# A change to a kernel

A Trainium2 kernel in Tile. Each change is traced through the code before it is run; then its result is given, and at the end why.

## The inputs

From the reference program:

~~~python
D_MODEL = 1024
BATCH = 1
SEQ = 256
DEPTH = 2
N_META = 16
CHUNK = 128
PAD = CHUNK
ROPE_THETA = 10000.0
EPS = 1e-6
LB_FLOOR = 1e-30
RET_HEADS = 4
RET_DK = 128
RET_DV = 256
HG_HEADS = 8
HG_DK = 128
HG_DV = 128
DA_HEADS = 8
DA_DH = 64
DA_DV = 2 * DA_DH
N_BRANCH = 3
BRANCH_WIDTH = 1024
D_FF = 2816
CONV_W = 3
Q_BLOCK = 128
MASK_VALUE = -1e30
RET_QK_W = RET_HEADS * RET_DK
RET_V_W = RET_HEADS * RET_DV
HG_K_W = HG_HEADS * HG_DK
HG_V_W = HG_HEADS * HG_DV
DA_QK_W = DA_HEADS * 2 * DA_DH
DA_V_W = DA_HEADS * DA_DV
IN_SPLITS = (RET_QK_W, RET_QK_W, RET_V_W, RET_V_W, HG_K_W, HG_K_W, HG_V_W, HG_V_W, DA_QK_W, DA_QK_W, DA_V_W, N_BRANCH * D_MODEL)
IN_WIDTH = sum(IN_SPLITS)
F32 = jnp.float32
kernel_name = 'hybrid_retention_hgrn2_diffattn_block'
_drawn_inputs = setup_inputs
def setup_inputs(seed: int = 0) -> dict:
    key = jax.random.key(seed)
    ks = jax.random.split(key, 16)
    def nrm(k, shape, scale):
        return jax.random.normal(k, shape, F32) * scale
    return {
        'x': nrm(ks[0], (BATCH, SEQ, D_MODEL), 1.0),
        'meta': nrm(ks[1], (N_META, D_MODEL), 1.0),
        'norm_mix_g': 1.0 + nrm(ks[2], (DEPTH, D_MODEL), 0.02),
        'w_in': nrm(ks[3], (DEPTH, D_MODEL, IN_WIDTH), D_MODEL ** -0.5),
        'w_branch': nrm(ks[4], (DEPTH, N_BRANCH, BRANCH_WIDTH, D_MODEL), BRANCH_WIDTH ** -0.5),
        'w_out': nrm(ks[5], (DEPTH, D_MODEL, D_MODEL), D_MODEL ** -0.5),
        'hg_lb': nrm(ks[6], (DEPTH, HG_K_W), 0.1),
        'da_lambda': nrm(ks[7], (DEPTH, 4, DA_DH), 0.1),
        'da_subln_g': 1.0 + nrm(ks[8], (DEPTH, DA_DV), 0.02),
        'norm_ffn_g': 1.0 + nrm(ks[9], (DEPTH, D_MODEL), 0.02),
        'w_ffn_in': nrm(ks[10], (DEPTH, D_MODEL, 2 * D_FF), D_MODEL ** -0.5),
        'ffn_conv_w': nrm(ks[11], (DEPTH, CONV_W, 2 * D_FF), CONV_W ** -0.5),
        'ffn_conv_b': nrm(ks[12], (DEPTH, 2 * D_FF), 0.01),
        'w_ffn_out': nrm(ks[13], (DEPTH, D_FF, D_MODEL), D_FF ** -0.5),
        'norm_final_g': 1.0 + nrm(ks[14], (D_MODEL,), 0.02),
    }
def setup_inputs(seed=0):
    import zlib
    import numpy as np
    out = dict(_drawn_inputs(seed))
    spreads = {}
    factors = {'da_subln_g': 4.753,
     'norm_ffn_g': 2.723,
     'ffn_conv_b': 5.683,
     'norm_final_g': 8.311,
     'hg_lb': 8.0}
    for name, (base, spread) in spreads.items():
        noise = np.random.default_rng([zlib.crc32(name.encode()), seed]).standard_normal(out[name].shape)
        drawn = base * np.exp(spread * noise) if base else spread * noise
        out[name] = __import__('jax').numpy.asarray(drawn.astype(out[name].dtype))
    for name, factor in factors.items():
        out[name] = (out[name] * factor).astype(out[name].dtype)
    return out
~~~

## The kernel

This version passes the check below. Parts that the changes do not touch are left out, as marked.

~~~python
import bisect
import heapq
import math
from contextlib import ExitStack
import numpy as np
import concourse.bass as bass
import concourse.tile as tile
from concourse import mybir
from concourse.bass_isa import ReduceOp
F32 = mybir.dt.float32
F32R = mybir.dt.float32r
U8 = mybir.dt.uint8
U16 = mybir.dt.uint16
AF = mybir.ActivationFunctionType
ALU = mybir.AluOpType
PSUM = bass.MemoryType.PSUM
ADD, SUB, MUL = ALU.add, ALU.subtract, ALU.mult
P = 128
DEPTH = 2
META = 16
SEQ = 256
T = META + SEQ
D = 1024
KD = D // P
FF = 2816
FK = FF // P
EPS = 1e-6
THETA = 10000.0
RET_HEADS, RET_DK = 4, 128
DA_DH = 64
MASKED = -1e30
LEVELS = (64, 32, 16, 8, 4, 2, 1)
TAIL = T - 2 * P
BANK = 512
CHUNK_TILES = 8
SLOTS = 14
RAWS, ROUNDED = 7, 5
LEAD = 6.0
MARGIN = 12.0
EARLY = 12.0
DEFER = 4
WARM = 11
MARKS = "+!*"
LATE = 3
ASIDE, LATER = 8, 6.0
AROUND = FK - 2
HOLD, PULL = 3.0, 8.0
SAFE = 1.0
SURE = 0.3
URGENT = 3
BASE = {"rq": 0, "rk": 4, "rv": 8, "rg": 16, "hq": 24, "hf": 32, "hi": 40, "hg": 48,
        "dq": 56, "dk": 64, "dv": 72, "m0": 80, "m1": 88, "m2": 96}
def _pairs(name, lo, hi):
    return [(name, j) for j in range(lo, hi)]
ORDER = (
# ... lines 56 to 74 left out
def _ktiles(name):
    return FK if name == "fo" else KD
def _ks(name):
    ks = list(range(_ktiles(name)))
    if name in BASE or name == "fi":
        return ks
    blocks = [ks[i : i + 4][::-1] for i in range(0, len(ks), 4)]
    if name == "wo":
        blocks[-1] = [5, 4, 7, 6]
    return sum(blocks, [])
# ... lines 85 to 106 left out
STREAM = sum(2 * _ktiles(n) for n, _ in ORDER if n[0] not in MARKS)
T0 = META - 2
FULL = ("rk", "rv", "hf", "hi", "dk", "dv")
def _moving(x, t0=0):
    return x.rearrange("p (two t) -> p t two", two=2)[:, t0 // 2 :, :]
def _stored(x, t0=0):
    if len(x.shape) == 2:
        return x.rearrange("p (two t) -> p two t", two=2)[:, :, t0 // 2 :]
    return x.rearrange("p a (two t) -> p a two t", two=2)[:, :, :, t0 // 2 :]
def _in_order(x):
    if len(x.shape) == 2:
        return x.rearrange("p (t two) -> p two t", two=2)
    return x.rearrange("p a (t two) -> p a two t", two=2)
def _took(columns):
    return max(0.1117, columns / 2400 + 0.0025)
def _rope_perm(d):
    out = []
    for q in range(d // 32):
        out += list(range(16 * q, 16 * q + 16))
        out += list(range(d // 2 + 16 * q, d // 2 + 16 * q + 16))
    return np.array(out)
def _columns(name, tile_):
    c = np.arange(tile_ * P, (tile_ + 1) * P)
    if name in ("rq", "rk"):
        return c[_rope_perm(128)]
    if name in ("dq", "dk"):
        p = _rope_perm(64)
        return c[np.concatenate([p, 64 + p])]
    return c
# ... lines 136 to 158 left out
def _rope_tables(d, reps):
    f = np.float32
    inv = f(THETA) ** (-np.arange(0, d, 2, dtype=f) / f(d))
    ang = np.arange(T, dtype=f)[None, :] * inv[:, None].astype(f)
    cos, sin = np.cos(ang).astype(f), np.sin(ang).astype(f)
    perm = _rope_perm(d)
    c = np.concatenate([cos, cos])[perm]
    s = np.concatenate([-sin, sin])[perm]
    return np.tile(c, (reps, 1)), np.tile(s, (reps, 1))
C_COS_R, C_SIN_R, C_COS_D, C_SIN_D, C_MASK, C_IDENT, C_OWN, C_DECT, C_FIRST, C_SUM, C_MAP, C_END = \
    np.cumsum([0, T, T, T, T, T, P, P, P, 4 * META, 4 * META, 2]).tolist()
def _constants():
# ... lines 171 to 178 left out
    def decay(keys, queries):
        gap = (queries[None, :] - keys[:, None]).astype(f)
        d = np.exp(lg[None, :, None] * np.maximum(gap, 0)[:, None, :]) * f(RET_DK ** -0.5)
        return np.where(gap[:, None, :] >= 0, d, 0).astype(f)
# ... lines 183 to 188 left out
    hd, m, q = k[:, None] // (2 * META), k[:, None] // META % 2, k[:, None] % META
    to, key = k[None, : 4 * META] // META, k[None, : 4 * META] % META
# ... lines 191 to 193 left out
    def level(s, keys, queries):
        q, key = np.arange(queries)[None, :], np.arange(keys)[:, None]
        return ((key // (2 * s) == q // s) & (key % (2 * s) < s)).astype(f)
    def odd(keys, queries):
        return (np.arange(keys)[:, None] == 2 * np.arange(queries)[None, :] + 1).astype(f)
    def even(keys, queries):
        return (np.arange(keys)[:, None] == np.arange(queries)[None, :] // 2 * 2).astype(f)
    lev = np.zeros((P, 2 * 64 + 192), f)
    block = [level(s, 32, 16) for s in LEVELS[2:6]] + [odd(32, 16), even(32, 32)]
    lev[:, :112] = np.tile(np.concatenate(block, axis=1), (4, 1))
# ... lines 204 to 206 left out
S_GM, S_GF, S_LB, S_SUB, S_CW, S_CB, S_END = np.cumsum(
    [0, DEPTH * KD, DEPTH * KD, DEPTH * 8, DEPTH, DEPTH * 3 * 2 * FK, DEPTH * 2 * FK]).tolist()
L_LAM, L_END = 5 * 64, 5 * 64 + DEPTH * 4 * DA_DH
def _small(norm_mix_g, norm_ffn_g, hg_lb, da_subln_g, ffn_conv_w, ffn_conv_b):
    def feat(a):
        a = a.reshape(-1, a.shape[-1] // P, P)
        return a.transpose(2, 0, 1).reshape(P, -1)
    parts = [feat(norm_mix_g), feat(norm_ffn_g), feat(hg_lb), feat(da_subln_g),
             feat(ffn_conv_w), feat(ffn_conv_b)]
    return np.ascontiguousarray(np.concatenate(parts, axis=1))
# ... lines 217 to 231 left out
    def __init__(self, engine, run, cost, key, func):
        self.engine, self.run, self.cost, self.key, self.func = engine, run, cost, key, func
        self.tiles, self.need, self.after, self.then, self.ready, self.fed, self.due = set(), 0, [], [], 0.0, 0.0, math.inf
class _Plan:
    LAG = {"pe": 0.20, "act": 0.13, "dve": 0.12, "pool": 0.15, "sp": 2.0}
    SAME = {"pe": 0.0, "act": 0.13, "dve": 0.12, "pool": 0.1, "sp": 0.0}
    FREE = 0.05
    SHARE = 0.35
    RELOAD = 8.0
    SWITCH = 1.3
    SETS = {AF.Exp: "le", AF.Ln: "le", AF.Silu: "silu", AF.Sigmoid: "sigmoid"}
    def __init__(self, tc):
        self.tc, self.nc = tc, tc.nc
        self.ops, self.seen, self.tag, self.room, self.same = [], {}, {}, {}, {}
        self.key = 0.0
        self.group = None
        self.psum = set()
        self.main = []
    def tile(self, pool, shape, dtype, tag, bufs, name):
        t = pool.tile(shape, dtype, tag=tag, name=name, bufs=bufs)
        n = t.tensor.name
        self.seen[n] = []
        if tag in ("main", "bank", "acc"):
            self.psum.add(n)
        self.tag[n] = tag
        self.room[tag] = bufs
        return t
    def own(self, *aps):
        name = aps[0].tensor.name
        self.seen[name] = []
        for ap in aps:
            self.same[ap.tensor.name] = name
    def _span(self, ap):
        step = ap.ap[0][0]
        lo = ap.offset % step
        hi = lo + 1 + sum((n - 1) * abs(s) for s, n in ap.ap[1:])
        if ap.tensor.name in self.psum:
            lo, hi = lo // BANK * BANK, -(-hi // BANK) * BANK
        if ap.dtype == U16:
            lo, hi = lo / 2, hi / 2
        return self.same.get(ap.tensor.name, ap.tensor.name), lo, hi
# ... lines 273 to 299 left out
    def hold(self, *tiles):
        for t in tiles:
            self.ops[-1].tiles.add(t.tensor.name)
    def queue(self, first, last):
        first.need += 1
        last.then.append(first)
    def in_turn(self, ops):
        taken, last = {}, {}
        for op in ops:
            for n in sorted(op.tiles):
                tag = self.tag[n]
                if n in taken:
                    self.queue(op, taken[n])
                    continue
                taken[n] = op
                if last.get(tag, op) is not op:
                    self.queue(op, last[tag])
                last[tag] = op
    def spread(self, ops, a, b):
        total = sum(o.cost + 0.25 for o in ops)
        at = 0.0
        for o in ops:
            o.key = a + (b - a) * at / total
            at += o.cost + 0.25
    def order(self):
# ... lines 325 to 334 left out
        held, out = set(), []
        engines = {"pe": 0.0, "act": 0.0, "dve": 0.0, "pool": 0.0, "sp": 0.0}
        later = {e: [] for e in engines}
        now = {e: [] for e in engines}
# ... lines 339 to 342 left out
        def push(op):
            nonlocal count
            count += 1
            heapq.heappush(later[op.engine], (op.ready, count, op))
# ... lines 347 to 349 left out
        def start(op, t):
            want = {}
            for n in op.tiles:
                if n not in held:
                    want[self.tag[n]] = want.get(self.tag[n], 0) + 1
            op.room = 0.0
            for tag, k in want.items():
                if len(free[tag]) < k:
                    return None
                op.room = max(op.room, sorted(free[tag])[k - 1])
            return max(t, op.room)
        def rank(op, t):
            if op.engine == "pe" and op not in mains:
                if max(op.fed, op.room) + SAFE > t:
                    return math.inf
                return op.key - PULL if beside and op.fed + SURE <= t else op.key + HOLD
            if op.due - reached < URGENT:
                return op.due - 1000.0
            late = 8.0 if op.func in self.SETS and self.SETS[op.func] != tables else 0.0
            return op.key + late
# ... lines 370 to 372 left out
        while len(out) < todo:
# ... lines 374 to 412 left out
            if e == "pool" and op.func is not None:
                if op.func != code:
                    code, t = op.func, max(t, engines[e] + self.RELOAD)
                engines["dve"] += self.SHARE * max(0.0, min(engines["dve"], t + cost) - t)
                sums.append((t, t + cost))
            if e == "dve":
                cost += self.SHARE * sum(max(0.0, min(b, t + cost) - max(a, t)) for a, b in sums[-2:])
            engines[e] = t + cost
# ... lines 421 to 443 left out
    def issue(self):
        order = [None] + self.order()
        with self.tc.manual_schedule():
            for op in order:
                if op is None:
                    self.nc.scalar.preload_act_table_set("natural_log_exp_and_others")
                else:
                    op.run()
class _Engine:
    def __init__(self, plan, engine, name, fixed, each):
        self.plan, self.engine, self.name, self.fixed, self.each = plan, engine, name, fixed, each
    def __getattr__(self, method):
        f = getattr(self.engine, method)
        def call(*args, **kw):
# ... lines 458 to 485 left out
            elif method == "dma_start":
                cost = self.fixed + self.each * n * outs[0].shape[0] + (0.7 if kw.get("transpose") else 0.0)
            self.plan.add(self.name, lambda: f(*args, **kw), cost, outs, ins, kind)
        return call
class _Weights:
    def __init__(self, plan, w, act, dve, sp):
        self.plan, self.w = plan, w
        self.act, self.dve, self.sp = act, dve, sp
        self.used = 0
        nc, size = plan.nc, 4 * CHUNK_TILES * P
        nc.alloc_sbuf_tensor("weights", [P, (RAWS + ROUNDED) * CHUNK_TILES * P], F32)
        base = nc.sbuf_base - (RAWS + ROUNDED) * size
        def place(name, i, dt):
            t = nc.alloc_sbuf_tensor_at(name, [P, CHUNK_TILES * P], dt, offset=base + i * size)
            return t.ap()
# ... lines 501 to 507 left out
    def next(self):
        c, i = divmod(self.used, CHUNK_TILES)
        self.used += 1
        if i == 0:
# ... lines 512 to 515 left out
            for p in range(pieces):
# ... lines 517 to 519 left out
                self.act.activation(hi[:, cols], raw[:, cols], AF.Copy)
                self.dve.tensor_tensor(out=lo[:, cols], in0=raw[:, cols], in1=hi[:, cols].bitcast(F32), op=SUB)
                for op in self.plan.ops[-2:]:
                    op.due = due
# ... lines 524 to 526 left out
    def chunk(self):
        for _ in range(CHUNK_TILES):
            self.next()
        return self.cut
def build(tc, a, depth=DEPTH, probe=None):
    with ExitStack() as ctx:
        plan = _Plan(tc)
        _trace(ctx, tc, plan, a, depth, probe or {})
        plan.issue()
    return plan
def _trace(ctx, tc, plan, a, depth, probe):
    nc = tc.nc
    act = _Engine(plan, nc.scalar, "act", 0.105, 0.833e-3)
    dve = _Engine(plan, nc.vector, "dve", 0.065, 1.052e-3)
    pe = _Engine(plan, nc.tensor, "pe", 0.0, 4 / 2400)
    pool = _Engine(plan, nc.gpsimd, "pool", 0.04, 0.85e-3)
    sync = _Engine(plan, nc.sync, "sp", 0.06, 4 / 360e3)
    act_queue = _Engine(plan, nc.scalar, "act", 0.06, 0.0)
    weights = _Weights(plan, a["w"], act, dve, sync)
    cp = ctx.enter_context(tc.tile_pool(name="cp", bufs=1))
    sp = ctx.enter_context(tc.tile_pool(name="sp", bufs=SLOTS))
    gp = ctx.enter_context(tc.tile_pool(name="gp", bufs=3))
    tp = ctx.enter_context(tc.tile_pool(name="tp", bufs=2))
    mp = ctx.enter_context(tc.tile_pool(name="mp", bufs=2, space=PSUM))
    bp = ctx.enter_context(tc.tile_pool(name="bp", bufs=2, space=PSUM))
    serial = [0]
    def new(pool_, shape, dt, tag, bufs, name):
        serial[0] += 1
        return plan.tile(pool_, shape, dt, tag, bufs, f"{name}_{serial[0]}")
    def fixed(shape, name, dt=F32):
        return new(cp, shape, dt, name, 1, name)
    def slot(name, dt=F32):
        return new(sp, [P, 4 * T], dt, "slot", SLOTS, name)
    def slot4(name, dt=F32):
        return slot(name, dt).rearrange("p (a t) -> p a t", a=4)
    def gate_tile(name):
        return new(gp, [P, KD, T], F32, "gate", 3, name)
    def temp(cols, tag, bufs=2):
        return new(tp, [P, cols], F32, tag, bufs, tag)
    def temp2(tag, bufs=2):
        return temp(2 * T, tag, bufs).rearrange("p (a t) -> p a t", a=2)
    def bank(name):
        return new(bp, [P, 512], F32, "bank", 2, name)
    def acc_bank(name):
        return new(bp, [P, 512], F32, "acc", 2, name)
    def tt(out, x, y, op):
        dve.tensor_tensor(out=out, in0=x, in1=y, op=op)
    def stt(out, x, s, y, op0, op1):
        dve.scalar_tensor_tensor(out=out, in0=x, scalar=s, in1=y, op0=op0, op1=op1)
    def ts(out, x, s1, s2, op0, op1=ALU.bypass):
        dve.tensor_scalar(out=out, in0=x, scalar1=s1, scalar2=s2, op0=op0, op1=op1)
    def pair(t, n=2):
        return t.unsqueeze(1).to_broadcast([t.shape[0], n, t.shape[1]])
    def note(name, t):
        if name in probe:
            sync.dma_start(probe[name], t)
# ... lines 583 to 601 left out
    plan.key = 18.0 + EARLY
    dve.tensor_copy(masks, once[:, :L_LAM])
    plan.key = -5.0
    def ones(value, name):
        t = fixed([P, P], name)
        pool.memset(t, value)
        return t
# ... lines 609 to 619 left out
    def x_tile(k, folded):
        return tuple(t[:, k % 4, :] for t in xs[1 if k >= 4 else 2 if folded else 0])
# ... lines 622 to 624 left out
    def lambda_init(li):
        return 0.8 - 0.6 * math.exp(-0.3 * li)
    def parameters():
# ... lines 628 to 633 left out
        tt(sm, e[:, 0], e[:, 1], ADD)
        dve.reciprocal(sm, sm)
        tt(e, e, pair(sm), MUL)
        tt(lbp[:, 0], e[:, 0], e[:, 0], SUB)
# ... lines 638 to 644 left out
        tt(pr, lp[:, :, 0, :], lp[:, :, 1, :], MUL)
        dve.tensor_reduce(out=sl, in_=pr, axis=mybir.AxisListType.X, op=ADD)
        act.activation(sl, sl, AF.Exp)
        for li in range(DEPTH):
# ... lines 649 to 653 left out
    def rsqrt(out, ms, scale=1.0):
        act.activation(out, ms, AF.Ln, bias=eps, scale=scale)
        act.activation(out, out, AF.Exp, scale=-0.5)
    class Norm:
        def __init__(self, g, first=0, adds=dve):
            self.g, self.first, self.adds = g, first, adds
            self.acc = temp2("sum", 1)[:, :, first:]
            self.rest = None
            self.folded = False
            self.pairs = 0
        def take(self, ks):
            for k in ks:
                hi, lo = (_stored(t) for t in x_tile(k, False))
                x = _in_order(h[:, k, :])
                act.activation(hi, x, AF.Identity, scale=self.g[:, k : k + 1])
                stt(lo, x, self.g[:, k : k + 1], hi.bitcast(F32), MUL, SUB)
        def square(self, ks):
            x = h[:, ks[0] : ks[-1] + 1, self.first :]
            if ks[0] == 0:
                act.activation(self.acc, x, AF.Square)
                return
            sq = temp2("two_c", 1)[:, : len(ks), self.first :]
            act.activation(sq, x, AF.Square)
            if ks[-1] == KD - 1 and len(ks) == 1:
                self.rest = sq[:, 0, :]
            else:
                acc = self.acc[:, : len(ks), :]
                self.adds.tensor_tensor(out=acc, in0=acc, in1=sq, op=ADD)
        def mean(self):
            tt(self.acc[:, 0, :], self.acc[:, 0, :], self.acc[:, 1, :], ADD)
            if self.adds is pool:
                self.ps = bank("ms")[:, self.first : T]
                pe.matmul(self.ps, ones_d, self.acc[:, 0, :], start=True, stop=True)
        def finish(self):
            if self.rest is None:
                self.mean()
            else:
                tt(self.acc[:, 0, :], self.acc[:, 0, :], self.rest, ADD)
            if self.adds is pool:
                rsqrt(rstd[:, self.first :], self.ps)
                return
            total = self.acc[:, 1, :]
            pool.partition_all_reduce(total, self.acc[:, 0, :], P, ReduceOp.add)
            rsqrt(rstd[:, self.first :], total, 1.0 / D)
# ... lines 698 to 713 left out
    def le_set():
        silus = [op for op in plan.ops if op.func == AF.Silu]
        op = plan.add("act", None, 0.0, [], [], AF.Ln)
        for before in silus:
            plan.queue(op, before)
    clock = [0.0]
    ahead = []
    def products(xs, name, j, t0=0):
# ... lines 722 to 725 left out
        tiles = turns.pop(0)
        main = lambda: new(mp, [P, 2, 512], F32, "main", 2, "main")[:, :, t0:T]
        if name == "fi" and j < AROUND and j % 2:
            ps = {j: [bank("fi")[:, t0:T], acc_bank("fi")[:, t0:T]]}
# ... lines 730 to 743 left out
            def run(o=to[i, f], wh=wh, wl=wl, hi=hi, lo=lo, first=not begun, last=left[i, f] == 0):
                nc.tensor.matmul(o, wh, hi, start=first, stop=False)
                nc.tensor.matmul(o, wh, lo, start=False, stop=False)
                nc.tensor.matmul(o, wl, hi, start=False, stop=last)
# ... lines 748 to 754 left out
    def evacuate(out, ps):
        factor = pair(rstd[:, T - ps.shape[2] :])
        if norm.folded:
            act.activation(out, ps, AF.Copy)
        elif norm.adds is pool and norm.pairs == 1:
            act.activation(out, ps, AF.Copy)
            plan.key += 2.0
            pool.tensor_tensor(out=out, in0=out, in1=factor, op=MUL)
        else:
            tt(out, ps, factor, MUL)
    def rotate(out, ps, table):
        t0 = T - ps.shape[2]
        sh = temp2("two_c", 1)[:, :, t0:]
        dve.stream_shuffle(sh, ps, mask=[(i + 16) % 32 for i in range(32)])
        tt(out, ps, pair(const[:, 2 * table * T + t0 : (2 * table + 1) * T]), MUL)
        tt(sh, sh, pair(const[:, (2 * table + 1) * T + t0 : (2 * table + 2) * T]), MUL)
        tt(out, out, sh, ADD)
    def both_tails(t, outer=None):
        dims = [list(t.ap[0]), [P, 2]] + ([outer] if outer else []) + [[1, TAIL]]
        return bass.AP(t.tensor, t.offset + P, dims)
    def split(hi, lo, x):
        act.activation(hi, x, AF.Copy)
        tt(lo, x, hi.bitcast(F32), SUB)
    def weave(hi, lo, x, t0):
        split(_stored(hi, t0), _stored(lo, t0), _in_order(x))
    def planes(name, n):
        return new(tp, [P, 4 * T], U16, "vsrc", 4, name)[:, : 2 * n].rearrange("p (i x) -> p i x", i=2)
    def to_tokens(src, vt, e):
        apart, turned = planes("apart", 4 * P), planes("turned", 4 * P)
        halves = lambda t, i: t.bitcast(U16).rearrange("p a (x two) -> p a x two", two=2)[:, :, :, i]
        top = vt if isinstance(vt, tuple) else None
        for i in range(2):
# ... lines 787 to 802 left out
    def flip(out, x):
        t = planes("turned", 2 * P)
        apart, turned = (t[:, i].rearrange("p (i x) -> p i x", i=2) for i in range(2))
        halves = lambda t, i: t.bitcast(U16).rearrange("p (x two) -> p x two", two=2)[:, :, i]
        for i in range(2):
            act.activation(apart[:, i], halves(x, i), AF.Copy)
        for i in range(2):
            sync.dma_start(turned[:, i].rearrange("p (b x) -> p b x", x=P), apart[:, i], transpose=True)
        for i in range(2):
            act.activation(halves(out, i), turned[:, i], AF.Copy)
    def tail_tokens(tails):
        vs = temp(P, "vs", 4)
        plan.key += 1.0
        flip(vs, tails)
        return vs
    def inverse(r, sq, n):
        pool.partition_all_reduce(r, sq, P, ReduceOp.add)
        rsqrt(r, r, 1.0 / n)
    def apart_values(name):
        cut = [slot(name, F32R) for _ in range(2)]
        rest = slot(name)
        return [(x[:, :BANK], x[:, BANK : 2 * BANK], rest[:, b * BANK : (b + 1) * BANK]) for b, x in enumerate(cut)]
    def two_parts(x):
        hi, lo = (new(tp, [P, T], F32R, tag, 2, tag)[:, : x.shape[1]] for tag in ("kt", "near"))
        weave(hi, lo, x, 0)
        return _moving(hi), _moving(lo)
    def thrice(o, v, ec, hi, lo, alone=False):
        wh, wl = (t[:, ec] for t in v[:2])
        def run():
            nc.tensor.matmul(o, wh, hi, start=True, stop=False)
            nc.tensor.matmul(o, wh, lo, start=False, stop=False)
            nc.tensor.matmul(o, wl, hi, start=False, stop=alone)
        plan.add("pe", run, 3 * _took(o.shape[-1]), [o], [wh, wl, hi, lo])
    def split_blocks(name, blocks, t0):
        his, los = [], []
        for x in blocks:
            hi, lo = slot4(name + "hi", F32R), slot4(name + "lo", F32R)
            weave(hi, lo, x[:, :, t0:], t0)
            his.append(hi)
            los.append(lo)
        return lambda k: (his[k // 4][:, k % 4, :], los[k // 4][:, k % 4, :])
    for li in range(depth):
        last = li == depth - 1
# ... lines 846 to 859 left out
        def ret_tail():
            q, k = (st[n][:, :, 2 * P :].unsqueeze(1).to_broadcast([P, 2, 4, TAIL]) for n in ("rq", "rk"))
            ks = temp(P, "tw")
            twice = lambda t: t.rearrange("p (e h t) -> p e h t", e=2, h=4)
            act.activation(twice(ks), k, AF.Copy)
            s1 = bank("s1")[:, :P]
# ... lines 866 to 915 left out
            for e in range(2):
                g = gate[:, hd * 2 + e, t0:]
                tt(g, g, r[:, t0:], MUL)
        def hg_heads():
            hs = range(4)
            tail = slice(2 * P, T)
            halves = lambda t, s, end=2 * P: t[:, :, :end].rearrange("p h (n two s) -> p h n two s", two=2, s=s)
            right = lambda t, s: halves(t, s, t.shape[2])[:, :, :, 1, :]
            tokens = lambda c, t: slice(c * P + 32 * t, c * P + 32 * t + 32)
            def fill(out, mask, x):
                s = out.shape[3]
                mask = mask.rearrange("p (n s) -> p n s", s=s).unsqueeze(1).to_broadcast([P, 8, 16 // s, s])
                dve.copy_predicated(out, mask, x.rearrange("p g (n s) -> p g n s", s=s))
            def blocks(calls, outs, ins):
                def run():
                    for o, keys, x in calls:
                        nc.tensor.matmul(o, keys, x, start=True, stop=True)
                plan.add("pe", run, 0.02 * len(calls) + 0.2, outs, ins)
            class Half:
                def __init__(self, b):
                    self.b = b
                    self.k, self.q, self.total = st[f"hf{b}"], st[f"hq{b}"], st[f"he{b}"]
                def begin(self):
                    col = lambda t, hd: t[:, li, 4 * self.b + hd : 4 * self.b + hd + 1]
                    k, q, total = self.k, self.q, self.total
                    for hd in hs:
                        ts(total[:, hd, :], total[:, hd, :], col(keep, hd), col(floor, hd), MUL, ADD)
                        ts(k[:, hd, :], k[:, hd, :], col(keep, hd), None, MUL)
                    self.at = slot4("at")
                    self.kt = temp(T, "kt")[:, : 4 * 4 * TAIL].rearrange("p (l h t) -> p l h t", l=4, h=4)
                    self.qt = qt = temp(12 * TAIL, "qt")
                    self.qt1, self.qt2 = (qt[:, c : c + 64].rearrange("p (h t) -> p h t", h=4) for c in (0, 64))
                    self.qt4, self.qt8 = (qt[:, c : c + 32].rearrange("p (h t) -> p h t", h=4) for c in (128, 160))
                    self.am = temp(4 * TAIL, "am", 3)
                    self.near = temp(T, "near")[:, : 8 * 32].rearrange("p (g t) -> p g t", g=8)
                    pool.memset(self.at[:, :, :P], 0.0)
                    pool.memset(self.am, 0.0)
                    pool.memset(self.near, 0.0)
                    self.extra = slot("extra")
                    self.odd = odd = self.extra[:, : 8 * P].rearrange("p (h c t) -> p h c t", h=4, c=2)
                    act.activation(self.qt2[:, :, 8:], right(q[:, :, tail], 1)[:, :, :, 0], AF.Copy)
                    act.activation(odd[:, :, :, 64:], q[:, :, : 2 * P].rearrange("p h (c n two) -> p h c n two", c=2, two=2)[:, :, :, :, 1], AF.Copy)
                    tt(right(q, 1), right(q, 1), right(total, 1), MUL)
                    self.room, self.at0 = slot("tot"), 0
                def quarters(self, out, x):
                    return [(out[32 * t : 32 * t + 32, 2 * hd + c], self.k[:, hd, c * P + 32 * t : c * P + 32 * t + 32], x(hd, c, t))
                            for hd in hs for c in range(2) for t in range(4)]
                def calls(self, s, pl):
                    k, q, odd = self.k, self.q, self.odd
                    wide = self.wide = pl[:, 256 * self.b : 256 * self.b + 256].rearrange("p (g t) -> p g t", g=8)
                    some = self.some = pl[:, 128 * self.b : 128 * self.b + 128].rearrange("p (g t) -> p g t", g=8)
                    if s == 1:
                        return self.quarters(wide, lambda hd, c, t: q[:, hd, tokens(c, t)]), [k, q]
                    if s == 2:
                        return self.quarters(wide.rearrange("p g (two t) -> p g two t", two=2),
                                             lambda hd, c, t: odd[:, hd, c, :].rearrange("p (two t) -> p two t", two=2)[:, :, 16 * t : 16 * t + 16]), [k, odd]
                    if s < 32:
                        return self.quarters(some.rearrange("p g (n s) -> p g n s", s=s), lambda hd, c, t: right(q[:, hd : hd + 1, tokens(c, t)], s)[:, 0]), [k, q]
                    if s == 32:
                        far = self.far = some.rearrange("p (h two) t -> p h (two t)", two=2)
                        return [(far[64 * n + 32 * c : 64 * n + 32 * c + 32, hd], k[:, hd, c * P + 64 * n : c * P + 64 * n + 32],
                                 q[:, hd, c * P + 64 * n + 32 : c * P + 64 * n + 64]) for hd in hs for n in range(2) for c in range(2)], [k, q]
                    far = self.far = pl[:, : 4 * 80].rearrange("p (h t) -> p h t", h=4)
                    calls = []
                    for hd in hs:
                        keys = lambda t: k[:, hd, t : t + 32]
                        lanes = [slice(t, t + 32) for t in range(0, P, 32)]
                        calls += [(far[lanes[t], hd, :64], keys(t // 2 * P + t % 2 * 32), q[:, hd, t // 2 * P + 64 : t // 2 * P + P]) for t in range(4)]
                        calls += [(far[lanes[t], hd, 64:], keys(P + 32 * t), self.last_q[:, hd, :] if t < 2 else q[:, hd, tail]) for t in range(4)]
                    return calls, [k, q, self.last_q]
                def ahead(self, s):
                    q = self.q
                    if s == 2:
                        act.activation(self.odd[:, :, :, :64].rearrange("p h c (n s) -> p h c n s", s=2),
                                       q[:, :, : 2 * P].rearrange("p h (c n two s) -> p h c n two s", c=2, two=2, s=2)[:, :, :, :, 1, :], AF.Copy)
                    elif s == 4:
                        self.at2 = self.extra[:, 4 * TAIL : 4 * (P + 2 * TAIL)].rearrange("p (h t) -> p h t", h=4)
                        pool.memset(self.at2, 0.0)
                    elif s == 32:
                        for t in range(4):
                            here = slice(32 * t, 32 * t + 32)
                            for c, to in enumerate((self.at, self.at2)):
                                act.activation(to[here, :, here], self.near[here].rearrange("p (h c) t -> p h c t", c=2)[:, :, c, :], AF.Copy)
                    elif s == 64:
                        self.last_q = self.extra[:, : 4 * TAIL].rearrange("p (h t) -> p h t", h=4)
                        tt(self.last_q, q[:, :, tail], self.total[:, :, 3:4].to_broadcast([P, 4, TAIL]), MUL)
                def behind(self, i, s):
                    k, q, at, near, wide, total = self.k, self.q, self.at, self.near, self.wide, self.total
                    if s == 1:
                        dve.copy_predicated(near, lev[:, 80:112].unsqueeze(1).to_broadcast([P, 8, 32]), wide)
                    elif s == 2:
                        fill(right(near, 2), lev[:, 48:64], wide[:, :, :16])
                        fill(right(near, 1), lev[:, 64:80], wide[:, :, 16:])
                    elif s < 32:
                        fill(right(near, s), lev[:, 16 * (i - 2) : 16 * (i - 1)], self.some)
                    elif s == 32:
                        for n in range(2):
                            for c in range(2):
                                x = self.far[64 * n + 32 * c : 64 * n + 32 * c + 32]
                                to = (at, self.at2)[c][64 * n : 64 * n + 32, :, 64 * n + 32 : 64 * n + 64]
                                if c:
                                    act.activation(to, x, AF.Copy)
                                else:
                                    dve.tensor_copy(to, x)
                    else:
                        far = self.far
                        dve.tensor_copy(at[:64, :, 64:P], far[:64, :, :64])
                        act.activation(self.at2[:64, :, 64:P], far[64:, :, :64], AF.Copy)
                        act.activation(self.at2[:, :, P:], far[:, :, 64:], AF.Copy)
                    if s <= 8:
# ... lines 1026 to 1028 left out
                        else:
                            to = {2: self.qt2[:, :, :8], 4: self.qt4, 8: self.qt8}[s]
                            act.activation(to.rearrange("p h (n s) -> p h n s", s=s), right(q[:, :, tail], s), AF.Copy)
                    end = 2 * P if s > 8 else T
                    n = end // (2 * s)
                    both = total[:, :, : 2 * n].rearrange("p h (n two) -> p h n two", two=2)
                    first = both[:, :, :, 0:1]
                    if s == 1:
                        qr = q.rearrange("p h (n two) -> p h n two", two=2)
                        tt(qr, qr, first.to_broadcast([P, 4, n, 2]), MUL)
                    else:
                        qr = halves(q, s, end)[:, :, :, 1, :]
                        tt(qr, qr, first.to_broadcast([P, 4, n, s]), MUL)
                    kl = halves(k, s, end)[:, :, :, 0, :]
                    tt(kl, kl, both[:, :, :, 1:2].to_broadcast([P, 4, n, s]), MUL)
                    self.total = self.room[:, self.at0 : self.at0 + 4 * n].rearrange("p (h n) -> p h n", h=4)
                    self.at0 += 4 * n
                    tt(self.total.unsqueeze(3), first, both[:, :, :, 1:2], MUL)
                def end(self):
                    k, q, kt, qt = self.k, self.q, self.kt, self.qt
                    pm = acc_bank("pm")
                    for i, cols in enumerate((slice(0, 128), slice(128, 192))):
                        pe.matmul(pm[:, cols], kt[:, 2 * i : 2 * i + 2].rearrange("p l h t -> p (l h t)"), qt[:, cols], start=True, stop=True)
                    amh = self.am[:64].rearrange("p (h t) -> p h t", h=4)
                    dve.copy_predicated(self.am[:64], inner[:, :64], pm[:64, :64])
                    low = pm[64:, 64:128].rearrange("p (h t) -> p h t", h=4)
                    for s, c, x in ((2, 64, low[:, :, :8]), (1, 96, low[:, :, 8:]), (4, 128, pm[:64, 128:160]), (8, 160, pm[64:, 160:192])):
                        if s > 2:
                            x = x.rearrange("p (h t) -> p h t", h=4)
                        split_q = lambda t: t.rearrange("p h (n s) -> p h n s", s=s)
                        lm = inner[:, c : c + 32].rearrange("p (h t) -> p h t", h=4)
                        dve.copy_predicated(right(amh, s), split_q(lm), split_q(x))
                    tt(q[:, :, tail], q[:, :, tail], self.total[:, :, 1:2].to_broadcast([P, 4, TAIL]), MUL)
                    for g in range(2):
                        px = bank("px")[:, : 2 * (P + TAIL)].rearrange("p (h t) -> p h t", h=2)
                        for j in range(2):
                            pe.matmul(px[:, j, :], k[:, 2 * g + j, :P], q[:, 2 * g + j, P:], start=True, stop=True)
                        act.activation(self.at[:, 2 * g : 2 * g + 2, P:], px, AF.Copy)
            two = [Half(b) for b in range(2)]
            for x in two:
                x.begin()
            for i, s in reversed(list(enumerate(LEVELS))):
                for x in two:
                    x.ahead(s)
                banks = [bank("lev") for _ in range(2 if s == 64 else 1)]
                calls, ins = [], []
                for x, pl in zip(two, banks * (3 - len(banks))):
                    mine, read = x.calls(s, pl)
                    calls += mine
                    ins += read
                blocks(calls, banks, ins)
                for x in two:
                    x.behind(i, s)
            for x in two:
                x.end()
            return [lambda x=x: hg_outputs(x.b, x.am, x.at, x.at2) for x in two]
        def hg_outputs(b, am, at, at2):
            vt = st[f"hvt{b}"]
            pt = bank("ht")[:, : 4 * TAIL]
            pe.matmul(pt, st[f"hvs{b}"], am, start=True, stop=True)
            inside = temp(4 * TAIL, "am", 3)
            act.activation(inside, pt, AF.Copy)
            for hd in range(4):
                g = st["hg"][:, 4 * b + hd, t0:]
                o = acc_bank("ho")
                ec = slice(hd * P, hd * P + P)
                thrice(o[:, t0:T], vt, ec, *two_parts(at[:, hd, t0:]))
                pe.matmul(o[:, P:T], vt[2][:, ec], at2[:, hd, :], start=False, stop=True)
                tt(o[:, 2 * P : T], o[:, 2 * P : T], inside[:, hd * TAIL : (hd + 1) * TAIL], ADD)
                sq = temp(T, "hsq", 3)
                act.activation(sq[:, t0:], o[:, t0:T], AF.Square)
                tt(g, o[:, t0:T], g, MUL)
                r = temp(T, "hr", 3)
                inverse(r[:, t0:], sq[:, t0:], P)
                tt(g, g, r[:, t0:], MUL)
        def da_first(b):
            q, k = st[f"dq{b}"], st[f"dk{b}"]
            scale = DA_DH ** -0.5
            x = temp(T + P + TAIL, "wts")
            qs, p, w = x[:, :P], x[:, P : P + 4 * META], x[:, 2 * P : 3 * P]
            nm, sm, cf = (x[:, 3 * P + i : 3 * P + i + 1] for i in range(3))
            pool.memset(qs, 0.0)
            for m in range(2):
                half = slice(64 * m, 64 * m + 64)
                act.activation(qs.rearrange("p (h m q) -> p h m q", h=4, m=2)[half, :, m, :], q[half, :, :META], AF.Copy)
            pool.memset(w, 0.0)
            turned = x[:, T : T + P]
            s = bank("ds")
            pe.matmul(s[:, : 4 * META].rearrange("p (h k) -> p h k", h=4), qs, k[:, :, :META], start=True, stop=True)
            dve.tensor_tensor_reduce(out=p, in0=s[:, : 4 * META], in1=const[:, C_FIRST:C_SUM], scale=1.0,
                                     scalar=-3e38, op0=ADD, op1=ALU.max, accum_out=nm)
            ts(nm, nm, -scale, None, MUL)
            act.activation(p, p, AF.Exp, bias=nm, scale=scale, accum_out=sm)
            dve.reciprocal(cf, sm)
            tt(cf, cf, fmap[:, li : li + 1], MUL)
            dve.tensor_reduce(out=w[:, :META], in_=p.rearrange("p (h k) -> p k h", h=4), axis=mybir.AxisListType.X, op=ADD)
            ts(w[:, :META], w[:, :META], cf, None, MUL)
            flip(turned, w)
# ... lines 1127 to 1130 left out
        def da_scores(b, heads):
            q, k = st[f"dq{b}"], st[f"dk{b}"]
            banks = [[bank("ds") for _ in range(2)], [acc_bank("ds") for _ in range(2)]]
            sb = [[temp(2 * T, tag) for tag in ("two_a", "two_b")] for _ in heads]
            tiles = ((META + P, T, 0), (META, META + P, T))
            def scores():
                for hd, ss in zip(heads, banks):
                    for q0, nk, at in tiles:
                        for m in range(2):
                            half = slice(64 * m, 64 * m + 64)
                            nc.tensor.matmul(ss[m][:, at : at + nk], q[half, hd, q0 : q0 + P], k[half, hd, :nk], start=True, stop=True)
            plan.add("pe", scores, 1.75, [x[:, : T + P + META] for ss in banks for x in ss],
                     [x[:, hd, :] for x in (q, k) for hd in heads])
            plan.hold(*sum(sb, []))
            return [(ss, p, temp(12, "dm")) for ss, p in zip(banks, sb)]
        def da_pair(b, heads):
            scale = DA_DH ** -0.5
# ... lines 1148 to 1151 left out
            for (ss, sb, _), (nm, _, _) in zip(lanes, parts):
                for i, m, cols in pairs:
                    mask = const[:, C_MASK + T - (cols.stop - cols.start) : C_MASK + T]
                    dve.tensor_tensor_reduce(out=sb[m][:, cols], in0=ss[m][:, cols], in1=mask, scale=1.0,
                                             scalar=-3e38, op0=ADD, op1=ALU.max, accum_out=nm[:, i, m : m + 1])
                ts(nm, nm, -scale, None, MUL)
            for hd, (_, sb, _), (nm, sm, cf) in zip(heads, lanes, parts):
                da_rest(b, hd, sb, nm, sm, cf, tiles)
        def da_rest(b, hd, sb, nm, sm, cf, tiles):
            vt, out = st[f"dvt{b}"], st[f"da{b}"]
            scale = DA_DH ** -0.5
            for i, (q0, nk, at) in enumerate(tiles):
                for m in range(2):
                    p = sb[m][:, at : at + nk]
                    act.activation(p, p, AF.Exp, bias=nm[:, i, m : m + 1], scale=scale, accum_out=sm[:, i, m : m + 1])
            dve.reciprocal(cf, sm)
            tt(cf[:, :, 1], cf[:, :, 1], nlam[:, li : li + 1].to_broadcast([P, 2]), MUL)
            for i, (q0, nk, at) in enumerate(tiles):
# ... lines 1170 to 1175 left out
            apart, turned = planes("apart", 3 * P), planes("turned", 3 * P)
            halves = lambda t, i: t.bitcast(U16).rearrange("p (x two) -> p x two", two=2)[:, :, i]
            for i in range(2):
                for c, n, at in ((0, 2 * P, P), (T, P, 0)):
# ... lines 1180 to 1192 left out
        def sub_norm(out, o):
            n = o.shape[1]
            sq = temp(T, "hsq", 3)[:, :n]
            act.activation(sq, o, AF.Square)
            act.activation(out, o, AF.Copy, scale=subg[:, li : li + 1])
            r = temp(T, "hr", 3)[:, :n]
            inverse(r, sq, P)
            tt(out, out, r, MUL)
        def da_tail(b):
# ... lines 1202 to 1204 left out
            w = temp(P, "tw")
            blocks = lambda t: t.rearrange("p (h t) -> p h t", t=TAIL)
            tt(blocks(w), pair(turned[:, P - TAIL : P], 8), blocks(const[:, C_OWN : C_OWN + P]), MUL)
            x = acc_bank("do")[:, :P]
# ... lines 1209 to 1214 left out
        def behind(f, until, apart=1, after=1):
            plan.group = ops = []
            rest = f()
            plan.group = None
            plan.in_turn(ops)
            mine = chains.setdefault(until[:2], [])
            mine.append((ops, after))
            if len(mine) > apart:
                before, which = mine[-1 - apart]
                plan.queue(ops[0], before[-which])
            jobs.append((until, clock[0], ops))
            return rest
        def settle(name):
            mine = [x for x in jobs if x[0] == name]
            jobs[:] = [x for x in jobs if x[0] != name]
            n = len(mine)
            for i, (_, begin, ops) in enumerate(mine):
                begin = max(begin, mine[0][1])
                span = clock[0] - MARGIN - begin
                step = span / (n + 1)
                plan.spread(ops, begin + i * step, begin + (i + 2) * step if n > 1 else begin + span)
        def block(name):
            if name not in st:
                st[name] = slot4(name)
            return st[name]
        def values(ps, vt, e):
            src = temp2("vsrc", 4)
            evacuate(src, ps)
            plan.key += 2.0
            to_tokens(src, vt, e)
            return src
        def residual():
# ... lines 1247 to 1250 left out
            for g, (t, c) in enumerate(((0, 0), (0, 1), (1, 0))):
                apart, turned = planes("apart", 4 * P), planes("turned", 4 * P)
                halves = lambda x, i: x.bitcast(U16).rearrange("p k (x two) -> p k x two", two=2)[:, :, :, i]
                for i in range(2):
                    act.activation(apart[:, i].rearrange("p (k x) -> p k x", k=4), halves(h[:, 4 * c : 4 * c + 4, META + t * P : META + (t + 1) * P], i), AF.Copy)
# ... lines 1256 to 1260 left out
        def final():
# ... lines 1262 to 1269 left out
            sq, old = st["sq"], st["old"]
            tokens = slice(META + P, T)
            plan.key = clock[0] - 1.0
            for k in range(4):
                pe.matmul(accs[1][1][:, k * P : (k + 1) * P], h[:, 4 + k, tokens], ident, is_transpose=True, start=k == 0, stop=False)
            cost = 3 * _took(BANK)
            groups = [(t, c) for t in range(2) for c in range(2)]
# ... lines 1277 to 1289 left out
                def run(o=o, wh=wh, wl=wl, gh=gh, gl=gl, first=k == 0 and not turned, end=k == FK - 1):
                    nc.tensor.matmul(o, gh, wh, start=first, stop=False)
                    nc.tensor.matmul(o, gl, wh, start=False, stop=False)
                    nc.tensor.matmul(o, gh, wl, start=False, stop=end)
# ... lines 1294 to 1314 left out
        for name, j in ORDER:
            if name == "+ret":
                behind(ret_tail, "ret", 2)
                for hd in range(RET_HEADS):
                    behind(lambda: ret_head(hd), "ret", 2)
            elif name == "+hg":
                st["hgo"] = behind(hg_heads, "hg")
            elif name in ("+hgoa", "+hgob"):
                behind(st["hgo"]["ab".index(name[4])], "hgo" + name[4])
            elif name in ("+daa", "+dab"):
                b = "ab".index(name[3])
                st[f"da{b}"] = slot4("da")
                behind(lambda: da_first(b), "da", 2)
                for g in range(2):
                    behind(lambda: da_pair(b, (2 * g, 2 * g + 1)), "da", 2, 8)
                behind(lambda: da_tail(b), "da", 2)
            elif name[0] == "!":
                settle(name[1:])
# ... lines 1333 to 1345 left out
            if name in BASE:
                lo = 0 if name in FULL else t0
                ps = products(lambda k: x_tile(k, norm.folded), name, j, lo)
                if name in ("rg", "hg", "m0", "m1", "m2"):
                    if j == 0:
# ... lines 1351 to 1418 left out
            elif name == "wo":
                hi, lo = st["yhi"], st["ylo"]
                ps = products(lambda k: (hi[k // 4][:, k % 4, :], lo[k // 4][:, k % 4, :]), name, j, t0)
                tt(h[:, both, t0:], h[:, both, t0:], ps, ADD)
                if j == 0:
# ... lines 1424 to 1428 left out
            elif name == "fi":
                ps = products(lambda k: x_tile(k, norm.folded), name, j, t0)
                first = META if last else 0
                if j % 4 == 0:
# ... lines 1433 to 1451 left out
                for f in range(2):
                    ft = j + f * FK
                    w = lambda i: small[:, S_CW + (li * 3 + i) * 2 * FK + ft : S_CW + (li * 3 + i) * 2 * FK + ft + 1]
                    bias = small[:, S_CB + li * 2 * FK + ft : S_CB + li * 2 * FK + ft + 1]
                    act.activation(c[:, f, first:], u[f][:, first - t0 :], AF.Identity, bias=bias, scale=w(2))
# ... lines 1457 to 1466 left out
            else:
                hi, lo = st["ghi"], st["glo"]
                ps = products(lambda k: (hi[k // 4][:, k % 4, :], lo[k // 4][:, k % 4, :]), name, j)
                if j == 0:
                    norm = Norm(small[:, S_GM + (li + 1) * KD : S_GM + (li + 2) * KD])
# ... lines 1472 to 1485 left out
def kernel(**inputs):
# ... lines 1487 to 1491 left out
    for name, v in arrays.items():
        feed[f"in_{name}"] = v
        args[name] = nc.dram_tensor(f"in_{name}", v.shape, mybir.dt.from_np(v.dtype), kind="ExternalInput").ap()
    args["out"] = nc.dram_tensor("out", (P, 2 * D), F32, kind="ExternalOutput").ap()
# ... lines 1496 to 1501 left out
~~~

## The check

Each version is built for the chip and then run in the instruction-level simulator with its race detector on. The run must end, and the outputs must be finite and agree with the reference within bounds. A version can fail by a data race, a semaphore race, a deadlock, NaN or inf, wrong values, a read of memory that it has not written, or a refusal by the build. The simulator fills memory that was never written with NaN and refuses most reads of bytes that still belong to an earlier tile. Tile gives a tile its slot at its first write; tiles of one tag take their slots in the order in which the code first writes them, while other ready work may be reordered; a deadlock over slots is found when the kernel is built.

## Change 1, to the kernel above

~~~diff
--- before.py
+++ after.py
@@ -957,8 +957,8 @@
                     act.activation(odd[:, :, :, 64:], q[:, :, : 2 * P].rearrange("p h (c n two) -> p h c n two", c=2, two=2)[:, :, :, :, 1], AF.Copy)
                     tt(right(q, 1), right(q, 1), right(total, 1), MUL)
                     self.room, self.at0 = slot("tot"), 0
-                def quarters(self, out, x):
-                    return [(out[32 * t : 32 * t + 32, 2 * hd + c], self.k[:, hd, c * P + 32 * t : c * P + 32 * t + 32], x(hd, c, t))
+                def quarters(self, out, x, n=32):
+                    return [(out[32 * t : 32 * t + n, 2 * hd + c], self.k[:, hd, c * P + 32 * t : c * P + 32 * t + n], x(hd, c, t))
                             for hd in hs for c in range(2) for t in range(4)]
                 def calls(self, s, pl):
                     k, q, odd = self.k, self.q, self.odd
@@ -970,7 +970,7 @@
                         return self.quarters(wide.rearrange("p g (two t) -> p g two t", two=2),
                                              lambda hd, c, t: odd[:, hd, c, :].rearrange("p (two t) -> p two t", two=2)[:, :, 16 * t : 16 * t + 16]), [k, odd]
                     if s < 32:
-                        return self.quarters(some.rearrange("p g (n s) -> p g n s", s=s), lambda hd, c, t: right(q[:, hd : hd + 1, tokens(c, t)], s)[:, 0]), [k, q]
+                        return self.quarters(some.rearrange("p g (n s) -> p g n s", s=s), lambda hd, c, t: right(q[:, hd : hd + 1, tokens(c, t)], s)[:, 0], 32 - s), [k, q]
                     if s == 32:
                         far = self.far = some.rearrange("p (h two) t -> p h (two t)", two=2)
                         return [(far[64 * n + 32 * c : 64 * n + 32 * c + 32, hd], k[:, hd, c * P + 64 * n : c * P + 64 * n + 32],
~~~

### Trace

1. Hunks in order.
- Hunk 1: `quarters` gains `n=32`; the output partition slice and the stationary column slice of `self.k` become `n` long. It touches the PSUM tile `bank("lev")` (tag "bank", 2 bufs) and `k`.
- Hunk 2: the `s < 32` call passes `n = 32 - s`; `s == 1` and `s == 2` keep the default.

2. Which trips change? `reversed(list(enumerate(LEVELS)))` gives (i, s) = (6,1), (5,2), (4,4), (3,8), (2,16), (1,32), (0,64). The changed line runs for s = 4, 8, 16, so n = 28, 24, 16. Trips s = 1, 2, 32, 64 emit the same matmuls as before.

3. Are the shapes legal? For s = 4, hd = 0, c = 0, t = 0: the output is `some[0:28, 0]`, shape [28, 4, 4]; the stationary is `k[:, 0, 0:28]`, [128, 28]; the moving operand is [128, 4, 4]. M = 28 on both sides. For s = 16, hd = 3, c = 1, t = 3: output partitions 96:112, group 7; keys 224:240. Starts stay at 0, 32, 64, 96, the column positions named by the Trainium skill, "TensorE: Matmul & The Clock Gate". Operand memories and dtypes are unchanged. The Trainium skill, "PSUM — Partial Sum Buffer", describes outputs whose M is no multiple of 32: data on the remaining partitions of the quadrant stays untouched. Every call has `start=True, stop=True`, so nothing accumulates and the written-bits do not matter.

4. What is left unwritten? In `some = pl[:, 128*b : 128*b+128]`, partitions 32t+28..31 (s = 4), 32t+24..31 (s = 8) and 32t+16..31 (s = 16) get no write in that trip's tile.

5. Who reads them? `fill(right(near, s), lev[:, 16*(i-2) : 16*(i-1)], self.some)` calls `dve.copy_predicated(out, mask, x.rearrange(...))` with `x` spanning all 128 partitions. The access pattern therefore covers the dropped rows.

6. Do the values reach `near`? The block is `level(s, 32, 16) for s in LEVELS[2:6]` = 16, 8, 4, 2, at columns 0, 16, 32, 48. For i = 4 the mask is `lev[:, 32:48]`, level 4; i = 3 gives 16:32, level 8; i = 2 gives 0:16, level 16. The mask needs `key % (2*s) < s`. For s = 4, keys 28..31 give 4..7; for s = 8, keys 24..31 give 8..15; for s = 16, keys 16..31 give 16..31. All are masked out, and the highest kept keys are 27, 23, 15. The predicated copy does not move the dropped rows, so `near` keeps its values. Wrong values and NaN propagation are closed by the mask, provided `masks`/`lev` are wired as printed.

7. Whose bytes does the read touch? Each trip calls `banks = [bank("lev") ...]`, a new tile of tag "bank" with `bufs` 2. At s = 1 one tile gets `wide` for b = 0, 1: columns 0:512, all 128 partitions. At s = 2 the next tile is written just as fully. At s = 4 a third tile takes one of the two slots, earlier held by those tiles or another "bank" tile such as "ds" or "fi". It receives only 28 rows per quadrant. Rows 28..31, columns 0:256, still belong to the earlier tile. Before the change, 4 × 32 rows × 8 groups × 16 columns covered `some` exactly, so the read was fully owned. No memset of `pl` appears in `ahead`, `calls` or `blocks`; the memsets there target `at`, `am`, `near` and `at2`. The read at s = 4, b = 0 spans bytes that this tile never wrote, which the simulator refuses. One doubt remains: the Trainium skill does not say whether the simulator counts masked-out source elements of a predicated copy as read. The operand's access pattern names them regardless.

8. Does other printed code read unowned rows under a mask? In `end`, `pm[:64, :64]`, `pm[64:, 64:128]` and `pm[:, 128:192]` come from matmuls with 2 × 4 × 16 = 128 stationary columns, so they are fully written. They give no evidence of tolerance. The s ≤ 8 branch (lines 1026 to 1028) is left out and is not relied on.

9. Ordering. `blocks(calls, banks, ins)` still declares the whole bank as output, and `_span` rounds PSUM to banks, so the plan's order is unchanged; `add` and `order` are left out. The `fill` still overlaps the written rows of each matmul, so Tile's read-after-write edges remain. The tile's slot comes at its first write, after release of the previous holder, which orders the stale rows against their old writer. No allocation, wait or tag count changes, so no deadlock or space issue arises.

10. Weighing. The arithmetic is preserved by the mask, and the shapes appear legal. The fault present on every schedule is the predicated copy at s = 4 in layer 0, reading PSUM rows 28..31 of each quadrant that still belong to an earlier "bank" tile. A pass is possible only if masked elements escape the ownership check. The forecast is a refused read of another tile's bytes.

Verdict before the run: it reads memory that it has not written, or goes out of bounds (chance of passing: 24 in 100).

### Result

The version read memory that it had not written, or went out of bounds.

~~~text
RuntimeError: Attempt to read data for psum tensor lev_66_157 (id: 13) accessed memory that's potentially conflicting with
  - lev_64_155 (line 251, 
~~~

## Trying a fix

Step 7 found this fault: `lev_66_157` is the s = 4 tile, and `lev_64_155`, two bank tiles earlier, is the s = 1 tile whose slot it reuses. The predicated copy's source names rows 28..31 of each quadrant, which only the s = 1 tile wrote.

~~~diff
--- before.py
+++ after.py
@@ -925,5 +925,5 @@
             def fill(out, mask, x):
                 s = out.shape[3]
-                mask = mask.rearrange("p (n s) -> p n s", s=s).unsqueeze(1).to_broadcast([P, 8, 16 // s, s])
+                mask = mask.rearrange("p (n s) -> p n s", s=s).unsqueeze(1).to_broadcast([out.shape[0], 8, 16 // s, s])
                 dve.copy_predicated(out, mask, x.rearrange("p g (n s) -> p g n s", s=s))
             def blocks(calls, outs, ins):
@@ -1008,5 +1008,7 @@
                         fill(right(near, 1), lev[:, 64:80], wide[:, :, 16:])
                     elif s < 32:
-                        fill(right(near, s), lev[:, 16 * (i - 2) : 16 * (i - 1)], self.some)
+                        for t in range(4):
+                            here = slice(32 * t, 32 * t + 32 - s)
+                            fill(right(near[here], s), lev[here, 16 * (i - 2) : 16 * (i - 1)], self.some[here])
                     elif s == 32:
                         for n in range(2):
~~~

Each copy now names only the 28, 24 or 16 rows that its quadrant's matmuls wrote, and the skipped rows had a zero mask, so `near` keeps its values. All operands of a copy start in one quadrant. The new risks are eighteen more vector instructions per layer, which shift the planned order, and shapes for s = 8 and 16 that the first run may not have reached. Slot counts stay unchanged, so a pass is likely. Chance of passing: 84 in 100.

The patched version passed the check.

The pass confirms that the refusal came from source rows that the trip's matmuls did not write, at s = 4 rows 28..31 of each quadrant, and shows that heights 24 and 16 run too; the patched version was not run on a chip. It cures the fault: each copy now names the rows written in its trip. "which only the s = 1 tile wrote" says too much: of the two tiles in the message only that one wrote there, but the printed lines do not exclude writes by earlier holders of the slot. It gives up one copy over 128 partitions for four shorter ones.

## Why change 1 failed

The rule comes from the check: most reads of bytes that still belong to an earlier tile are refused. The two runs show that the source elements that a mask drops count as read there. Before the change, 4 × 32 written rows covered all 128 partitions of `some`, which protected the same read. By the printed mask the stale rows are never copied, so likely only the checker objects; a chip was not run.

The trace in hindsight. The forecast was right, by the real cause. Step 7 decided it. One detail there is false: "the memsets there target `at`, `am`, `near` and `at2`" places four in `ahead`, `calls` or `blocks`; only the `at2` memset is in `ahead`, the other three are in `begin`. None touches `pl`, so the finding stands. The two runs settle step 7's doubt: the full source was refused, and the source cut to the written rows passed. The earlier holder was another "lev" tile. Step 6 rested on the left-out wiring of `lev`, step 9 on the left-out `add` and `order`; the patched version, with the same short matmuls, supports both in the simulator.

To carry over. When a change shrinks the partitions that matmuls write into a fresh PSUM tile, compare them with the full access pattern of every reader. The simulator refuses a predicated copy whose source spans an earlier tile's bytes even where the mask drops them.
